# A change to a kernel

A Trainium2 kernel in raw Bass. Each change is traced through the code before it is run; then its result is given, and at the end why.

## The inputs

From the reference program:

~~~python
D_MODEL = 1024
BATCH = 1
SEQ = 512
DEPTH = 1
CTX_LEN = 256
GRID_W = 64
RET_W = D_MODEL // 2
RET_HEADS = 4
RET_HEAD_DIM = RET_W // RET_HEADS
FOURIER_W = D_MODEL - RET_W
FOURIER_GROUPS = 4
FOURIER_GROUP_DIM = FOURIER_W // FOURIER_GROUPS
MIX_W = RET_W + FOURIER_W
IN_W = 4 * RET_W + FOURIER_W
D_FF = ((8 * D_MODEL // 3 + 127) // 128) * 128
CONV_WIDTH = 3
CHUNK = 128
ROPE_BASE = 10000.0
NORM_EPS = 1e-6
N_MOD = 6
CONV_WIDTH_2 = D_MODEL // 2
CONV_KERNEL = 31
N_HEADS = 8
HEAD_DIM = 64
ATT_WIDTH = N_HEADS * HEAD_DIM
N_BRANCH = 2
D_FF_2 = -(-8 * D_MODEL // (3 * 256)) * 256
IN_COLS = 2 * CONV_WIDTH_2 + 3 * ATT_WIDTH + N_BRANCH * D_MODEL
Q_BLOCK = 128
EPS = 1e-6
_drawn_inputs = setup_inputs
def setup_inputs(seed=0):
    out = dict(first_inputs(seed))
    for name, value in second_inputs(seed + 1).items():
        if name != "x":
            out[name + "_2"] = value
    return out
def setup_inputs(seed=0):
    import zlib
    import numpy as np
    out = dict(_drawn_inputs(seed))
    spreads = {}
    factors = {'conv_b': 5.012,
     'pre_mix_g_2': 5.974,
     'post_mix_g_2': 6.766,
     'pre_ffn_g_2': 16.84,
     'post_ffn_g_2': 29.122,
     'conv_b_2': 8.0,
     'conv_ln_g_2': 29.369,
     'conv_ln_b_2': 28.141}
    for name, (base, spread) in spreads.items():
        noise = np.random.default_rng([zlib.crc32(name.encode()), seed]).standard_normal(out[name].shape)
        drawn = base * np.exp(spread * noise) if base else spread * noise
        out[name] = __import__('jax').numpy.asarray(drawn.astype(out[name].dtype))
    for name, factor in factors.items():
        out[name] = (out[name] * factor).astype(out[name].dtype)
    return out
~~~

## The kernel

This version passes the check below. Parts that the changes do not touch are left out, as marked.

~~~python
from contextlib import ExitStack
import numpy as np
import concourse.bass as bass
from concourse import mybir
P = 128
D, L, LC = 1024, 512, 256
KT = D // P
TT, TC = L // P, LC // P
HEADS, HD = 4, 128
RET = HEADS * HD
GROUPS = 4
FF = ((8 * D // 3 + 127) // 128) * 128
FT = FF // P
ROW = 64
NH2, HD2 = 8, 64
CW = 512
CT = CW // P
# ... lines 18 to 21 left out
C_KV, C_Q, C_F, C_DFT, C_G = 0, 4, 6, 8, 10
C_OUT = 12
C_UP = 16
C_DOWN = C_UP + FT
C_U = C_DOWN + 12
C_K2, C_V2, C_Q2, C_GATES = C_U + 4, C_U + 6, C_U + 8, C_U + 10
C_MERGE = C_GATES + 8
C_O = C_MERGE + 4
C_UP2 = C_O + 4
C_DOWN2 = C_UP2 + FT
# ... lines 32 to 38 stand in the diff
        ("cw2", TAPS * CT), ("cb2", CT), ("lng", CT), ("lnb", CT), ("dec", 2 * HEADS), ("mpos", 2 * TC)]
# ... lines 40 to 52 left out
SHIFT_AT, SCALE_AT, GATE_AT = {1: 8, 2: 32, 3: 56}, {1: 16, 2: 40, 3: 64}, {0: 0, 1: 24, 2: 48, 3: 72}
SP_AT = (0, P, 3 * P, 6 * P)
BAND = L + (TT - 1) * P
def build(nc, weights, ada, x_t, ctx_t, vecs, rope, band, pos, csd, masks, out):
    F, R = mybir.dt.float32, mybir.dt.float32r
    ALU, ACT = mybir.AluOpType, mybir.ActivationFunctionType
    mult, add, sub = ALU.mult, ALU.add, ALU.subtract
    stack = ExitStack()
    with stack:
        KB = 1024
        base = [(nc.sbuf_base + 31) // 32 * 32]
        def fix(name, shape, dt=F):
            size = int(np.prod(shape[1:])) * 4
            t = nc.alloc_sbuf_tensor_at(name, shape, dt, offset=base[0])
            base[0] += (size + 31) // 32 * 32
            return t
        def over(name, shape, at, dt=F):
            return nc.alloc_sbuf_tensor_at(name, shape, dt, offset=int(at))
        xT = fix("xT", [P, KT, L])
        H0 = base[0]
        hH, hL = fix("hH", [P, KT, L], R), fix("hL", [P, KT, L], R)
        raw = fix("raw", [P, 2, CH])
        WH, WL = fix("WH", [P, 2, CH], R), fix("WL", [P, 2, CH], R)
        ada_half = fix("ada_half", [P, 2, CH // 2])
        vec = fix("vec", [P, NV])
        ones = fix("ones", [P, P])
        csil = fix("csil", [P, KT, 2])
        csil2 = fix("csil2", [P, KT])
        rstd = fix("rstd", [P, L])
        scratch = fix("scratch", [P, 2, L])
        ada_acc = fix("ada_acc", [P, 2, 256])
        mod0 = fix("mod0", [P, 16, 2])
        mod = fix("mod", [P, 2 * ADA_LATER])
        gm = fix("gm", [P, 2, KT])
        gp = fix("gp", [P, KT])
        lg = fix("lg", [P, 3, 2 * HEADS])
        eps = fix("eps", [P, 1])
        ident2 = fix("ident2", [2, 2])
        zeta = fix("zeta", [P, 2, HEADS, TC])
        U = base[0]
# ... lines 93 to 97 left out
        tmp0 = over("tmp0", [P, 4, L], U + 32 * KB)
        kctmp = over("kctmp", [P, 2, 256], U + 40 * KB)
        sH, sL = over("sH", [P, 2, HEADS, P], U + 48 * KB, R), over("sL", [P, 2, HEADS, P], U + 52 * KB, R)
        hcH, hcL = over("hcH", [P, KT, LC], U + 56 * KB, R), over("hcL", [P, KT, LC], U + 64 * KB, R)
# ... lines 102 to 106 left out
        vcH, vcL = over("vcH", [P, TC, 256], U + 80 * KB, R), over("vcL", [P, TC, 256], U + 82 * KB, R)
        ropeT = over("ropeT", [P, 2, L], U + 84 * KB)
# ... lines 109 to 115 stand in the diff
        comb = over("comb", [P, L], U + 75.5 * KB)
        oT = over("oT", [P, HEADS, L], U + 77.5 * KB)
        fH, fL = over("fH", [P, GROUPS, L], U, R), over("fL", [P, GROUPS, L], U + 8 * KB, R)
# ... lines 119 to 121 left out
        tmp1 = over("tmp1", [P, 4, L], U)
# ... lines 123 to 134 left out
        spF = over("spF", [P, 2, L], H0 + 24 * KB)
# ... lines 136 to 142 stand in the diff
            def __getattr__(self, name):
# ... lines 144 to 150 left out
        def v(name, i, n=1):
            return vec[:, VAT[name] + i:VAT[name] + i + n]
        def step(n, of):
            return 1 if n < of - 1 else 17 - of
# ... lines 155 to 162 left out
            def link(self, ins):
                self.n += 1
                ins.then_inc(self.sem, 1)
                self.eng.wait_ge(self.sem, self.n if self.extra is None else self.extra + self.n)
# ... lines 167 to 172 left out
        def _(sp):
# ... lines 174 to 191 left out
            def load_chunk(c, slot):
                sp.wait_ge(s.lo_done, c - 1)
                sp.dma_start(raw[:, slot, :], weights[c]).then_inc(raw_in[slot], 16)
# ... lines 195 to 198 left out
            def load_job(a):
                for j in range(2):
                    load_half_job(a, j)
            job = 1
            for c in range(2, C_UP + 3):
# ... lines 204 to 227 stand in the diff
            sp.dma_start(mask_in[:, :, :], masks).then_inc(s.mask_in, 16)
            with sp.Fori((C_MERGE + 2) // 2, N_CHUNKS // 2) as i:
# ... lines 230 to 236 left out
        def _(pool):
# ... lines 238 to 240 left out
        def _(act):
            A = nc.scalar.activation
            own = Chain(act, s.act_own)
            def split_hi(c, slot, first=False):
                act.wait_ge(raw_in[slot], c * 8 + 16 - 8 * slot)
# ... lines 246 to 264 stand in the diff
                    act.wait_ge(s.csq_used, k - 1)
                A(scratch[:, k % 2, 0:LC], ctxT[:, k, :], ACT.Square).then_inc(s.csq_ready, 1)
            def squares_of_x(m):
                for k in range(KT):
# ... lines 269 to 271 left out
                            act.wait_ge(s.csq_used, KT)
# ... lines 273 to 286 stand in the diff
            act.wait_ge(s.lg_ready, 1)
            for d in range(2):
                for h in range(HEADS):
                    A(zeta[:, d, h, :], v("mpos", d * TC, TC), ACT.Exp,
                      scale=lg[:, 0, d * HEADS + h:d * HEADS + h + 1]).then_inc(s.zeta_exp, 1)
            act.wait_ge(s.csd_in, 16)
            A(csdH[:, :], csd_in[:, :], ACT.Copy).then_inc(s.csd_hi, 1)
            split_hi(0, 0, True)
            for q in range(4):
# ... lines 296 to 307 stand in the diff
                    act.wait_ge(summed, i - 1)
                A(tmp[0:64, i % 2, :], pb[64:128, :], ACT.Copy)
                A(tmp[64:128, i % 2, :], pb[0:64, :], ACT.Copy).then_inc(swapped, 1)
                act.wait_ge(summed, i + 1)
                A(dst[:, head, :], tmp[:, 2 + i % 2, :], ACT.Copy).then_inc(hi, 1)
# ... lines 313 to 316 left out
            for p in range(2):
# ... lines 318 to 332 left out
                act.wait_ge(s.mm_done, done(2 * p + 1, 2, 3))
                A(vcH[:, :, :], bank[2][:, :].rearrange("p (t e) -> p t e", t=2), ACT.Copy).then_inc(s.vc_hi, 1)
            for p in range(2):
                split_hi(C_Q + p + 1, 1 - p)
                for n in range(2):
# ... lines 338 to 367 stand in the diff
                    i = 2 * g + n
                    if g == GROUPS:
# ... lines 370 to 379 left out
            for p in range(2):
                split_hi(C_G + p + 1, 1 - p)
                for n in range(2):
                    i = 2 * p + n
                    act.wait_ge(s.mm_done, done(C_G + p, n, 2))
                    if i >= 2:
                        act.wait_ge(s.mix_lo, GROUPS + i - 1)
                    A(scratch[:, i % 2, :], bank[n][:, :], ACT.Silu).then_inc(s.g_silu, 1)
                    act.wait_ge(s.g_mul, i + 1)
# ... lines 389 to 411 stand in the diff
                            split_hi(c0 + 3 * p + j + 1, (3 * p + j + 1) % 2)
# ... lines 413 to 431 stand in the diff
            split_hi(C_UP + 1, 1)
            with act.Fori(0, FT // 2) as i:
                for j in range(2):
                    for x, tmp in enumerate((tA, tB)):
                        act.wait_ge(s.mm_done, 32 * i + done(C_UP + j, x, 2))
# ... lines 437 to 455 left out
            for c0, ready in ((C_K2, s.k2_hi), (C_V2, s.v2_hi), (C_Q2, s.q2_hi)):
                for i in range(4):
# ... lines 458 to 466 left out
                    else:
                        A(q2H[:, i, :], bank[i][:, :], ACT.Copy, scale=HD2 ** -0.5).then_inc(ready, 1)
            for p in range(8):
                split_hi(C_GATES + p + 1, (p + 1) % 2)
                for n in range(2):
# ... lines 472 to 478 stand in the diff
                w = P * (i % 4 + 1)
# ... lines 480 to 489 left out
            for i in range(4 * NH2 + 5):
# ... lines 491 to 500 left out
                if i >= 8 and i % 4 == 0:
# ... lines 502 to 504 left out
                    A(q2H[r:r + 64, h // 2, :], bank[4 + h % 2][r:r + 64, :], ACT.Copy).then_inc(s.o2_hi, 1)
            for k in range(CT):
                act.wait_ge(s.ln_center, k + 1)
                if k >= 2:
# ... lines 509 to 515 stand in the diff
                A(cH[:, k, :], cacc[:, k, :], ACT.Copy).then_inc(s.c_hi, 1)
# ... lines 517 to 533 left out
        def _(dve):
            V = nc.vector
            TT_, TS, STT = V.tensor_tensor, V.tensor_scalar, V.scalar_tensor_tensor
# ... lines 537 to 540 left out
            def ada_half_job(a, slot, half, c_col):
                dve.wait_ge(ada_in[half], 16 * a + 16)
                for k in range(4):
                    w = ada_half[:, half, 256 * k:256 * k + 256]
                    if half == k == 0:
                        ins = TS(ada_acc[:, slot, :], w, c_col(0), None, mult)
                    else:
                        ins = STT(ada_acc[:, slot, :], w, c_col(4 * half + k), ada_acc[:, slot, :], mult, add)
                    if k < 3:
                        own.link(ins)
                    else:
                        ins.then_inc(s.ada_read, 1)
                        dve.wait_ge(s.ada_read, 2 * a + (half + 1))
            def ada_job(a, slot, c_col, first=False):
                if not first:
                    dve.wait_ge(s.ada_summed, a - 1)
                for half in range(2):
                    ada_half_job(a, slot, half, c_col)
            ada_next = [0]
            def ada_now():
# ... lines 561 to 580 stand in the diff
            own.link(TS(lg[:, 0, :], dec, 0.0, None, ALU.min))
            dve.wait_ge(s.lg_ln, 1)
            own.link(TT_(lg[:, 0, :], lg[:, 0, :], lg[:, 1, :], sub))
            TS(lg[:, 1, :], lg[:, 0, :], -1.0, None, mult)
            TS(lg[:, 2, :], lg[:, 0, :], float(L + 1), None, mult).then_inc(s.lg_ready, 1)
            dve.wait_ge(s.zeta_exp, 2 * HEADS)
            own.link(TS(zeta[:, :, :, :], zeta[:, :, :, :], HD ** -0.5, None, mult))
            dve.wait_ge(s.csd_hi, 1)
            TT_(csdL[:, :], csd_in[:, :], csdH[:, :], sub).then_inc(s.csd_lo, 1)
            split_lo(0, 0)
            dve.wait_ge(s.mod0_done, 4)
            for j in range(2):
                b3 = bank[4][:, 0:32].rearrange("p (n j) -> p n j", j=2)
# ... lines 594 to 607 stand in the diff
                    dve.wait_ge(s.rope_in, 16)
# ... lines 609 to 647 left out
            for p in range(2):
# ... lines 649 to 652 left out
                if p == 0:
# ... lines 654 to 694 stand in the diff
                for n in range(2):
# ... lines 696 to 714 left out
            def post_gain(m):
                at = GATE_AT[m]
                own.link(TT_(gp[:, :], mod[:, at:at + KT], v(f"p{m}", 0, KT), mult))
# ... lines 718 to 727 stand in the diff
                if m == 3:
                    return
# ... lines 730 to 738 stand in the diff
                    split_lo(c0 + p + 1, (p + 1) % 2)
                    for _ in range(jobs):
# ... lines 741 to 744 left out
            def down_phase(m, c0, free0, skip):
                post_gain(m)
                for p in range(4):
                    for j in range(3):
# ... lines 749 to 769 stand in the diff
                for j in range(2):
# ... lines 771 to 779 left out
                    for x, (t, b, w) in enumerate(views):
                        STT(t[:, :, 0:ROW - 1], b[:, :, 1:ROW], vec[:, bass.ds(2 * i + w + 4 * FT, 1)],
                            t[:, :, 0:ROW - 1], mult, add).then_inc(s.bank_free, 1)
                    split_lo(2 * i + (C_UP + j + 2), j)
                    dve.wait_ge(s.bank_free, 4 * i + (B_UP + 2 * j + 2))
                    dve.wait_ge(s.ffn_silu, 2 * i + (j + 1))
                    TT_(tB[:, j, :], tA[:, j, :], tB[:, j, :], mult).then_inc(s.ffn_mul, 1)
                    if j == 0:
                        dve.wait_ge(s.ada_summed, i + JOBS_UP)
                    ada_half_job(i + JOBS_UP, 1, j, lambda k: csil2[:, k:k + 1])
                    dve.wait_ge(s.ffn_hi, 2 * i + (j + 1))
# ... lines 791 to 801 stand in the diff
                    o = conv_n[0]
# ... lines 803 to 805 left out
                    shift, k = divmod(o, CT)
# ... lines 807 to 861 left out
            own.link(TS(rstd[:, :], bank[6][:, :], 1.0 / CW, None, mult))
# ... lines 863 to 869 stand in the diff
                dve.wait_ge(s.c_hi, k + 1)
                TT_(cL[:, k, :], cacc[:, k, :], cH[:, k, :], sub).then_inc(s.c_lo, 1)
# ... lines 872 to 896 left out
        def _(pe):
# ... lines 898 to 906 left out
            def project(o, slot, n, src_h, src_l, ks, start=True, stop=True, ready=None):
                for x, (kb, k) in enumerate(ks):
                    if ready is not None:
                        pe.wait_ge(ready[0], ready[1] + k + 1)
                    wh, wl = wblock(slot, kb, P * n, P * n + P)
                    ins = mm3(o, wh, wl, src_h[:, k, :], src_l[:, k, :], start and x == 0, stop and x == len(ks) - 1)
                return ins
            ALL = [(k, k) for k in range(KT)]
            ada_next = [0]
            def ada_sum(a, slot, col):
                pe.wait_ge(s.ada_read, 2 * a + 2)
                for j in range(2):
                    ins = mm(bank[7][:, col(j)], ada_acc[:, slot, P * j:P * j + P], ones[:, 0:1], start=True, stop=True,
                             skip_group_check=True)
                ins.then_inc(s.ada_summed, 1)
            def ada_now():
                a = ada_next[0] - 1
# ... lines 924 to 930 stand in the diff
                pe.wait_ge(ready, count)
                ins = mm(bank[b][:, 0:width], ones[:, :], src, start=(n == 0), stop=(n == of - 1))
                ins.then_inc(final if n == of - 1 and final is not None else done_s, 1)
# ... lines 934 to 1011 left out
            for p in range(2):
                have(C_Q + p)
                for n in range(2):
# ... lines 1015 to 1018 left out
                    project(bank[n][:, :], p, n, hH, hL, ALL).then_inc(s.mm_done, step(n, 2))
                if p == 0:
# ... lines 1021 to 1026 stand in the diff
                if i < TT * HEADS:
                    h, j = divmod(i, TT)
                    if i >= 2:
                        pe.wait_ge(s.a_mul, i - 1)
# ... lines 1031 to 1033 left out
                if i >= 2:
                    h, j = divmod(i - 2, TT)
                    pe.wait_ge(s.a_lo, i - 1)
                    if j == 0 and h >= 2:
                        pe.wait_ge(s.o_sum, h - 1)
# ... lines 1039 to 1049 stand in the diff
                    for d in range(2):
# ... lines 1051 to 1070 stand in the diff
                        for half in range(2):
                            ts = slice(P * (2 * n + half), P * (2 * n + half) + P)
# ... lines 1073 to 1091 left out
            for p in range(2):
                have(C_G + p)
                for n in range(2):
                    if p:
                        pe.wait_ge(s.g_silu, n + 1)
                    else:
# ... lines 1098 to 1107 stand in the diff
                    mm(bank[5][:, :], ones[:, :], scratch[:, k % 2, :], start=(k == 0), stop=(k == KT - 1))\
# ... lines 1109 to 1111 left out
            def out_phase(m, c0, free0, src_h, src_l, ready, jobs=0):
                for p in range(4):
                    have(c0 + p)
                    for n in range(2):
# ... lines 1116 to 1118 left out
                        else:
# ... lines 1120 to 1130 stand in the diff
                for p in range(4):
                    for j in range(3):
# ... lines 1133 to 1135 left out
                        for n in range(2):
# ... lines 1137 to 1139 left out
                            ins = project(bank[t % 4][:, :], c % 2, n, GH, GL, ks, j == 0, j == 2,
                                          ready=(ready, 0) if p == 0 and n == 0 else None)
                            if j == 2:
# ... lines 1143 to 1155 stand in the diff
            out_phase(0, C_OUT, B_OUT, mixH, mixL, None, 1)
            with pe.Fori(0, FT // 2) as i:
# ... lines 1158 to 1169 left out
            for i in range(4):
                have(C_U + i)
                for x in range(2):
# ... lines 1173 to 1178 stand in the diff
                    if n == 0:
# ... lines 1180 to 1269 left out
def col(i, width=P):
# ... lines 1271 to 1273 left out
    def put(c, w, cols, at=0):
# ... lines 1275 to 1332 left out
    decays = np.concatenate([np.asarray(ret_decay_fwd)[0], np.asarray(ret_decay_bwd)[0]])
# ... lines 1334 to 1352 left out
~~~

## The check

Each version is built for the chip and then run in the instruction-level simulator with its race detector on. The run must end, and the outputs must be finite and agree with the reference within bounds. A version can fail by a data race, a semaphore race, a deadlock, NaN or inf, wrong values, a read of memory that it has not written, or a refusal by the build. The simulator fills memory that was never written with NaN and refuses most reads of bytes that still belong to an earlier tile.

## Change 1, to the kernel above

~~~diff
--- before.py
+++ after.py
@@ -32,7 +32,7 @@
 N_CHUNKS = C_DOWN2 + 12
 ADA_FIRST = 8
 ADA_LATER = 40
-JOBS_UP = 18
+JOBS_UP = 14
 JOBS_DOWN = JOBS_UP + FT // 2
 VECS = [("c", KT), ("cc", KT), ("c2", KT), ("b_ada", 48), ("b_ada2", 48), ("g0", KT), ("p0", KT), ("g1", KT),
         ("p1", KT), ("g2", KT), ("p2", KT), ("g3", KT), ("p3", KT), ("cw", 3 * 2 * FT), ("cb", 2 * FT),
@@ -109,7 +109,8 @@
         bandT = over("bandT", [P, BAND], U + 88 * KB)
         posT = over("posT", [P, L], U + 91.5 * KB)
         csdH, csdL = over("csdH", [P, 256], U + 93.5 * KB, R), over("csdL", [P, 256], U + 94.5 * KB, R)
-        decay = over("decay", [P, BAND], U + 56 * KB)
+        decay = (over("decay0", [P, BAND], U + 56 * KB), over("decay1", [P, BAND], U + 96 * KB))
+        sqacc = over("sqacc", [P, L], U + 99.5 * KB)
         xi = over("xi", [P, 2, L], U + 59.5 * KB)
         aF = over("aF", [P, 2, L], U + 63.5 * KB)
         aH, aL = over("aH", [P, 2, L], U + 67.5 * KB, R), over("aL", [P, 2, L], U + 71.5 * KB, R)
@@ -136,7 +137,7 @@
         atF = over("atF", [P, 2, L], H0 + 28 * KB)
         mask_in = over("mask_in", [P, 4, P], H0 + 28 * KB)
         cH, cL = over("cH", [P, CT, L], H0, R), over("cL", [P, CT, L], H0 + 8 * KB, R)
-        assert U + 96 * KB <= nc.sbuf_usable_end, (U, nc.sbuf_usable_end)
+        assert U + 101.5 * KB <= nc.sbuf_usable_end, (U, nc.sbuf_usable_end)
         bank = [stack.enter_context(nc.psum_tensor(f"bank{i}", [P, 512], F)) for i in range(8)]
         sems = {}
         class Sems:
@@ -204,24 +205,23 @@
                 load_chunk(c, c % 2)
                 if c == 2 or c - 2 in (C_DFT + 1, C_G):
                     continue
-                for _ in range(5 if c - 2 == C_F else 1):
-                    load_job(job)
-                    job += 1
-            assert job == 19, job
+                load_job(job)
+                job += 1
+            assert job == JOBS_UP + 1, job
             load_chunk(C_UP + 3, 1)
             with sp.Fori(0, FT // 2) as i:
                 for j in range(2):
                     load_chunk(2 * i + (C_UP + 4 + j), j)
                     load_half_job(i + JOBS_UP + 1, j)
             load_job(JOBS_DOWN + 1)
-            with sp.Fori(0, 4) as i:
+            with sp.Fori(0, 6) as i:
                 for j in range(2):
                     load_chunk(2 * i + (C_DOWN + 4 + j), j)
                     load_job(2 * i + (JOBS_DOWN + 2 + j))
-            load_chunk(C_DOWN + 12, 0)
+            load_chunk(C_DOWN + 16, 0)
             load_job(ADA_LATER - 1)
-            load_chunk(C_DOWN + 13, 1)
-            with sp.Fori((C_DOWN + 14) // 2, (C_MERGE + 2) // 2) as i:
+            load_chunk(C_DOWN + 17, 1)
+            with sp.Fori((C_DOWN + 18) // 2, (C_MERGE + 2) // 2) as i:
                 for j in range(2):
                     load_chunk(2 * i + j, j)
             sp.wait_ge(s.mm_done, 16 * C_MERGE)
@@ -246,19 +246,20 @@
                 if not first:
                     act.wait_ge(s.mm_done, 16 * c - 16)
                 A(WH[:, slot, :], raw[:, slot, :], ACT.Copy).then_inc(s.hi_done, 1)
-            def norm_hi(m, tmp, hi, width, mul_s, aff_s, done_s, shift, gain):
+            def norm_hi(m, tmp, hi, width, mul_s, done_s, shift):
                 for k in range(KT):
-                    t = tmp[:, k % 4, 0:width]
-                    if k % 2 == 0:
-                        act.wait_ge(mul_s, m * KT + k + 1)
-                        own.link(A(t, t, ACT.Identity, bias=shift(k), scale=gain(k)))
-                    else:
-                        act.wait_ge(aff_s, m * (KT // 2) + k // 2 + 1)
-                    A(hi[:, k, :], t, ACT.Copy).then_inc(done_s, 1)
+                    act.wait_ge(mul_s, m * KT + k + 1)
+                    A(hi[:, k, :], tmp[:, k % 4, 0:width], ACT.Identity, bias=shift(k)).then_inc(done_s, 1)
+            def inverse_root(to, mean_of, scale, ready):
+                own.link(A(to, mean_of, ACT.Ln, bias=eps[:, :], scale=scale))
+                A(to, to, ACT.Exp, scale=-0.5).then_inc(ready, 1)
+            def pin_ln_exp():
+                act.preload_act_table_set("natural_log_exp_and_others")
             act.wait_ge(s.vec_in, 16)
             A(csil[:, :, 0], v("c", 0, KT), ACT.Silu).then_inc(s.csil_ready, 1)
             A(csil[:, :, 1], v("cc", 0, KT), ACT.Silu).then_inc(s.csil_ready, 1)
             A(csil2[:, :], v("c2", 0, KT), ACT.Silu).then_inc(s.csil_ready, 1)
+            pin_ln_exp()
             act.wait_ge(s.ctx_in, 16)
             for k in range(KT):
                 if k >= 2:
@@ -273,14 +274,14 @@
                     else:
                         act.wait_ge(s.x_new, (m - 1) * KT + k + 1)
                         if k < 2:
-                            act.wait_ge(s.ysq_used, m * KT)
+                            act.wait_ge(s.ystat_done, m)
                     if k >= 2:
                         act.wait_ge(s.xsq_used, m * KT + k - 1)
                     A(scratch[:, k % 2, :], xT[:, k, :], ACT.Square).then_inc(s.xsq_ready, 1)
             squares_of_x(0)
             act.wait_ge(s.csq_used, KT)
             act.wait_ge(s.eps_ready, 1)
-            A(rstd[:, 0:LC], bank[6][:, 0:LC], ACT.Sqrt, bias=eps[:, :], scale=1.0 / D).then_inc(s.croot_ready, 1)
+            inverse_root(rstd[:, 0:LC], bank[6][:, 0:LC], 1.0 / D, s.croot_ready)
             act.wait_ge(s.lg_abs, 1)
             own.link(A(lg[:, 1, :], lg[:, 1, :], ACT.Exp))
             A(lg[:, 1, :], lg[:, 1, :], ACT.Ln, bias=1.0).then_inc(s.lg_ln, 1)
@@ -296,12 +297,11 @@
                 act.wait_ge(s.mod0_sum, 2 * q + 2)
                 A(m0row[:, 4 * P * q:4 * P * (q + 1)], bank[q][0:2, :], ACT.Copy).then_inc(s.mod0_row, 1)
             act.wait_ge(s.mod0_ready, 2)
-            norm_hi(0, tmp0, hcH, LC, s.cnorm_mul, s.cnorm_aff, s.hc_hi, lambda k: mod0[:, k, 1:2],
-                    lambda k: gm[:, 1, k:k + 1])
+            norm_hi(0, tmp0, hcH, LC, s.cnorm_mul, s.hc_hi, lambda k: mod0[:, k, 1:2])
             act.wait_ge(s.cnorm_mul, KT)
             act.wait_ge(s.xsq_used, KT)
-            A(rstd[:, :], bank[5][:, :], ACT.Sqrt, bias=eps[:, :], scale=1.0 / D).then_inc(s.xroot_ready, 1)
-            norm_hi(0, tmp0, hH, L, s.norm_mul, s.norm_aff, s.h_hi, lambda k: mod0[:, k, 0:1], lambda k: gm[:, 0, k:k + 1])
+            inverse_root(rstd[:, :], bank[5][:, :], 1.0 / D, s.xroot_ready)
+            norm_hi(0, tmp0, hH, L, s.norm_mul, s.h_hi, lambda k: mod0[:, k, 0:1])
             def rope_tile(i, tmp, pb, dst, head, done, swapped, summed, hi):
                 act.wait_ge(s.mm_done, done)
                 if i >= 2:
@@ -338,30 +338,49 @@
                     rope_tile(2 * p + n, qtmp, bank[n], qH, 2 * p + n, done(C_Q + p, n, 2), s.q_swap, s.q_sum, s.q_hi)
                 if p == 0:
                     states_hi(1)
-            for h in range(HEADS):
+            pin_ln_exp()
+            def decays(h):
                 act.wait_ge(s.decay_arg, h + 1)
-                A(decay[:, :], decay[:, :], ACT.Exp).then_inc(s.decay_ready, 1)
+                A(decay[h % 2][:, :], decay[h % 2][:, :], ACT.Exp).then_inc(s.decay_ready, 1)
+            def token_decays(h):
                 if h:
                     act.wait_ge(s.cross_read, h)
                 A(xi[:, 0, :], posT[:, :], ACT.Exp, scale=lg[:, 0, h:h + 1]).then_inc(s.xi_ready, 1)
                 A(xi[:, 1, :], posT[:, :], ACT.Exp, scale=lg[:, 1, HEADS + h:HEADS + h + 1],
                   bias=lg[:, 2, HEADS + h:HEADS + h + 1]).then_inc(s.xi_ready, 1)
-                for j in range(TT):
-                    i = TT * h + j
-                    act.wait_ge(s.a_mul, i + 1)
-                    if i >= 2:
-                        act.wait_ge(s.pv_done, i - 1)
-                    A(aH[:, i % 2, :], aF[:, i % 2, :], ACT.Copy).then_inc(s.a_hi, 1)
+            def o_square(h):
                 act.wait_ge(s.o_sum, h + 1)
                 A(scratch[:, 1, :], oT[:, h, :], ACT.Square).then_inc(s.osq_ready, 1)
+            def o_root(h):
                 act.wait_ge(s.ostat_done, h + 1)
-                A(scratch[:, 0, :], bank[1][:, :], ACT.Sqrt, bias=eps[:, :], scale=1.0 / HD).then_inc(s.oroot_ready, 1)
+                if h:
+                    act.wait_ge(s.o_norm, h)
+                inverse_root(rstd[:, :], bank[1][:, :], 1.0 / HD, s.oroot_ready)
+            decays(0)
+            token_decays(0)
+            for i in range(TT * HEADS):
+                h, j = divmod(i, TT)
+                act.wait_ge(s.a_mul, i + 1)
+                if i >= 2:
+                    act.wait_ge(s.pv_done, i - 1)
+                A(aH[:, i % 2, :], aF[:, i % 2, :], ACT.Copy).then_inc(s.a_hi, 1)
+                if j == 1 and h < HEADS - 1:
+                    decays(h + 1)
+                if j == 1 and h:
+                    o_square(h - 1)
+                if j == 3 and h < HEADS - 1:
+                    token_decays(h + 1)
+                if j == 3 and h:
+                    o_root(h - 1)
+            o_square(HEADS - 1)
             for p in range(2):
                 split_hi(C_F + p + 1, 1 - p)
                 for n in range(2):
                     i = 2 * p + n
                     act.wait_ge(s.mm_done, done(C_F + p, n, 2))
-                    A(fH[:, i, :], bank[n][:, :], ACT.Copy).then_inc(s.f_hi, 1)
+                    A(fH[:, i, :], bank[2 + n][:, :], ACT.Copy).then_inc(s.f_hi, 1)
+                    if i == 0:
+                        o_root(HEADS - 1)
             split_hi(C_DFT + 1, 1)
             for g in range(GROUPS + 1):
                 for n in range(2):
@@ -389,23 +408,26 @@
                     A(mixH[:, i, :], scratch[:, i % 2, :], ACT.Copy).then_inc(s.mix_hi, 1)
             def out_squares(m, n, done_at):
                 act.wait_ge(s.mm_done, done_at)
-                if n >= 2:
-                    act.wait_ge(s.ysq_used, m * KT + n - 1)
+                if n >= 3:
+                    act.wait_ge(s.ysq_used, 6 * m + n - 2)
                 elif m == 0:
                     act.wait_ge(s.mix_lo, KT)
                 elif m == 2:
                     act.wait_ge(s.mg_lo, KT)
-                A(scratch[:, n % 2, :], bank[n % 4][:, :], ACT.Square).then_inc(s.ysq_ready, 1)
+                to = sqacc[:, :] if n == 0 else scratch[:, n % 2, :]
+                A(to, bank[n % 4][:, :], ACT.Square).then_inc(s.ysq_ready, 1)
             def out_root(m):
-                act.wait_ge(s.ysq_used, (m + 1) * KT)
-                A(rstd[:, :], bank[4][:, :], ACT.Sqrt, bias=eps[:, :], scale=1.0 / D).then_inc(s.root_ready, 1)
+                act.wait_ge(s.ystat_done, m + 1)
+                inverse_root(rstd[:, :], bank[4][:, :], 1.0 / D, s.root_ready)
             def out_norm_square(m, c0):
+                pin_ln_exp()
                 for p in range(4):
                     split_hi(c0 + p + 1, (p + 1) % 2)
                     for n in range(2):
                         out_squares(m, 2 * p + n, done(c0 + p, n, 2))
                 out_root(m)
             def down_square(m, c0, skip):
+                pin_ln_exp()
                 for p in range(4):
                     for j in range(3):
                         if 3 * p + j != skip:
@@ -413,19 +435,17 @@
                     for n in range(2):
                         out_squares(m, 2 * p + n, done(c0 + 3 * p + 2, n, 2))
                 out_root(m)
-            def shift_gain(m):
-                at = SHIFT_AT[m]
-                return lambda k: mod[:, at + k:at + k + 1], lambda k: gm[:, 0, k:k + 1]
             def x_root(m):
                 act.wait_ge(s.xsq_used, (m + 1) * KT)
                 if m:
                     act.wait_ge(s.x_new, m * KT)
-                A(rstd[:, :], bank[5][:, :], ACT.Sqrt, bias=eps[:, :], scale=1.0 / D).then_inc(s.xroot_ready, 1)
+                inverse_root(rstd[:, :], bank[5][:, :], 1.0 / D, s.xroot_ready)
             def next_norm(m):
                 squares_of_x(m)
                 x_root(m)
                 act.wait_ge(s.gm_ready, m)
-                norm_hi(m, tmp1, hH, L, s.norm_mul, s.norm_aff, s.h_hi, *shift_gain(m))
+                at = SHIFT_AT[m]
+                norm_hi(m, tmp1, hH, L, s.norm_mul, s.h_hi, lambda k: mod[:, at + k:at + k + 1])
             out_norm_square(0, C_OUT)
             next_norm(1)
             act.preload_act_table(ACT.Silu)
@@ -472,7 +492,7 @@
                     i = 2 * p + n
                     act.wait_ge(s.mm_done, done(C_GATES + p, n, 2))
                     A(gates[:, i, :], bank[i % 4][:, :], ACT.Sigmoid).then_inc(s.gate_sig, 1)
-            act.preload_act_table_set("natural_log_exp_and_others")
+            pin_ln_exp()
             act.wait_ge(s.mask_in, 16)
             A(maskR[:, :, :], mask_in[:, :, :], ACT.Copy).then_inc(s.mask_ready, 1)
             def attn_exp(i):
@@ -509,7 +529,7 @@
                     act.wait_ge(s.lnsq_used, k - 1)
                 A(scratch[:, k % 2, :], cacc[:, k, :], ACT.Square).then_inc(s.lnsq_ready, 1)
             act.wait_ge(s.lnvar_done, 1)
-            A(rstd[:, :], bank[5][:, :], ACT.Sqrt, bias=eps[:, :], scale=1.0 / CW).then_inc(s.lnroot_ready, 1)
+            inverse_root(rstd[:, :], bank[5][:, :], 1.0 / CW, s.lnroot_ready)
             for k in range(CT):
                 act.wait_ge(s.ln_mul, k + 1)
                 own.link(A(cacc[:, k, :], cacc[:, k, :], ACT.Silu, scale=v("lng", k), bias=v("lnb", k)))
@@ -561,20 +581,17 @@
                 a = ada_next[0]
                 ada_next[0] += 1
                 ada_job(a, a % 2, (lambda k: csil[:, k, 0:1]) if a < 16 else (lambda k: csil2[:, k:k + 1]), a < 2)
-            def norm_lo(m, tmp, src, width, hi, lo, shift, gain, mul_s, aff_s, hi_s, lo_s):
+            def norm_lo(m, tmp, src, width, hi, lo, shift, gain, mul_s, hi_s, lo_s):
                 for k in range(KT + 2):
                     if k < KT:
-                        t = tmp[:, k % 4, 0:width]
                         if k >= 4:
                             dve.wait_ge(lo_s, m * KT + k - 3)
-                        TT_(t, src[:, k, :], rstd[:, 0:width], mult).then_inc(mul_s, 1)
-                        if k % 2:
-                            dve.wait_ge(mul_s, m * KT + k + 1)
-                            TS(t, t, gain(k), shift(k), mult, add).then_inc(aff_s, 1)
+                        STT(tmp[:, k % 4, 0:width], src[:, k, :], gain(k), rstd[:, 0:width], mult, mult)\
+                            .then_inc(mul_s, 1)
                     if k >= 2:
                         q = k - 2
                         dve.wait_ge(hi_s, m * KT + q + 1)
-                        TT_(lo[:, q, :], tmp[:, q % 4, 0:width], hi[:, q, :], sub).then_inc(lo_s, 1)
+                        STT(lo[:, q, :], tmp[:, q % 4, 0:width], shift(q), hi[:, q, :], add, sub).then_inc(lo_s, 1)
             dve.wait_ge(s.vec_in, 16)
             dec = v("dec", 0, 2 * HEADS)
             STT(lg[:, 1, :], dec, -1.0, dec, mult, ALU.min).then_inc(s.lg_abs, 1)
@@ -594,14 +611,12 @@
                 own.link(TT_(mod0[:, :, j], b3[:, :, j], v("b_ada", 0, 16), add))
                 STT(gm[:, j, :], mod0[:, 8:16, j], 1.0, v("g0", 0, KT), add, mult).then_inc(s.mod0_ready, 1)
             dve.wait_ge(s.croot_ready, 1)
-            own.link(V.reciprocal(rstd[:, 0:LC], rstd[:, 0:LC]))
             dve.wait_ge(s.xsq_used, KT)
             norm_lo(0, tmp0, ctxT, LC, hcH, hcL, lambda k: mod0[:, k, 1:2], lambda k: gm[:, 1, k:k + 1],
-                    s.cnorm_mul, s.cnorm_aff, s.hc_hi, s.hc_lo)
+                    s.cnorm_mul, s.hc_hi, s.hc_lo)
             dve.wait_ge(s.xroot_ready, 1)
-            own.link(V.reciprocal(rstd[:, :], rstd[:, :]))
             norm_lo(0, tmp0, xT, L, hH, hL, lambda k: mod0[:, k, 0:1], lambda k: gm[:, 0, k:k + 1],
-                    s.norm_mul, s.norm_aff, s.h_hi, s.h_lo)
+                    s.norm_mul, s.h_hi, s.h_lo)
             def rope_tile(i, tmp, pb, hi, lo, head, done_at, swapped, summed, hi_s, lo_s):
                 dve.wait_ge(s.mm_done, done_at)
                 if i == 0:
@@ -654,41 +669,63 @@
                     states_lo(1)
                 ada_now()
             dve.wait_ge(s.band_in, 16)
-            for h in range(HEADS):
-                own.link(TS(decay[:, :], bandT[:, :], lg[:, 1, HEADS + h:HEADS + h + 1], None, mult))
-                STT(decay[:, :], bandT[:, :], lg[:, 0, h:h + 1], decay[:, :], mult, ALU.min).then_inc(s.decay_arg, 1)
-                dve.wait_ge(s.decay_ready, h + 1)
-                for j in range(TT + 1):
-                    i = TT * h + j
-                    if j < TT:
-                        dve.wait_ge(s.s_done, i + 1)
-                        if i >= 2:
-                            dve.wait_ge(s.a_lo, i - 1)
-                        at = (TT - 1 - j) * P
-                        STT(aF[:, i % 2, :], bank[4 + i % 2][:, :], HD ** -0.5, decay[:, at:at + L], mult, mult)\
-                            .then_inc(s.a_mul, 1)
-                    if j:
-                        dve.wait_ge(s.a_hi, i)
-                        TT_(aL[:, (i - 1) % 2, :], aF[:, (i - 1) % 2, :], aH[:, (i - 1) % 2, :], sub)\
-                            .then_inc(s.a_lo, 1)
+            def decay_args(h):
+                if h >= 2:
+                    dve.wait_ge(s.a_mul, TT * (h - 1))
+                own.link(TS(decay[h % 2][:, :], bandT[:, :], lg[:, 1, HEADS + h:HEADS + h + 1], None, mult))
+                STT(decay[h % 2][:, :], bandT[:, :], lg[:, 0, h:h + 1], decay[h % 2][:, :], mult, ALU.min)\
+                    .then_inc(s.decay_arg, 1)
+            def cross(h):
                 dve.wait_ge(s.cross_done, h + 1)
                 dve.wait_ge(s.xi_ready, 2 * h + 2)
+                if h:
+                    dve.wait_ge(s.o_sum, h)
                 TT_(comb[:, :], bank[2][:, :], xi[:, 0, :], mult)
                 TT_(scratch[:, 0, :], bank[3][:, :], xi[:, 1, :], mult).then_inc(s.cross_read, 1)
+            def cross_sum(h):
                 dve.wait_ge(s.cross_read, h + 1)
                 own.link(TT_(comb[:, :], comb[:, :], scratch[:, 0, :], add))
+            def o_add(h):
                 dve.wait_ge(s.pv_done, TT * h + TT)
                 TT_(oT[:, h, :], bank[6 if h % 2 == 0 else 0][:, :], comb[:, :], add).then_inc(s.o_sum, 1)
+            def o_scale(h):
                 dve.wait_ge(s.oroot_ready, h + 1)
-                own.link(V.reciprocal(scratch[:, 0, :], scratch[:, 0, :]))
-                TT_(oT[:, h, :], oT[:, h, :], scratch[:, 0, :], mult).then_inc(s.o_norm, 1)
-                ada_now()
+                TT_(oT[:, h, :], oT[:, h, :], rstd[:, :], mult).then_inc(s.o_norm, 1)
+            decay_args(0)
+            for i in range(TT * HEADS + 1):
+                h, j = divmod(i, TT)
+                if i < TT * HEADS:
+                    if j == 0:
+                        dve.wait_ge(s.decay_ready, h + 1)
+                    dve.wait_ge(s.s_done, i + 1)
+                    if i >= 2:
+                        dve.wait_ge(s.a_lo, i - 1)
+                    at = (TT - 1 - j) * P
+                    STT(aF[:, i % 2, :], bank[4 + i % 2][:, :], HD ** -0.5, decay[h % 2][:, at:at + L], mult, mult)\
+                        .then_inc(s.a_mul, 1)
+                if i:
+                    dve.wait_ge(s.a_hi, i)
+                    TT_(aL[:, (i - 1) % 2, :], aF[:, (i - 1) % 2, :], aH[:, (i - 1) % 2, :], sub)\
+                        .then_inc(s.a_lo, 1)
+                if j == 0 and h < HEADS - 1:
+                    decay_args(h + 1)
+                if j == 0 and h >= 2:
+                    o_scale(h - 2)
+                if j == 1 and h:
+                    o_add(h - 1)
+                if j == 2:
+                    cross(h)
+                if j == 3:
+                    cross_sum(h)
+            o_add(HEADS - 1)
             for p in range(2):
                 split_lo(C_F + p + 1, 1 - p)
                 for n in range(2):
                     i = 2 * p + n
                     dve.wait_ge(s.f_hi, i + 1)
-                    TT_(fL[:, i, :], bank[n][:, :], fH[:, i, :], sub).then_inc(s.f_lo, 1)
+                    TT_(fL[:, i, :], bank[2 + n][:, :], fH[:, i, :], sub).then_inc(s.f_lo, 1)
+                    if i == 0:
+                        o_scale(HEADS - 1)
                 ada_now()
             split_lo(C_DFT + 1, 1)
             for g in range(GROUPS + 1):
@@ -718,10 +755,15 @@
             def out_tile(m, n):
                 dve.wait_ge(s.ysq_ready, m * KT + n + 1)
                 TS(yT[:, n, :], bank[n % 4][:, :], gp[:, n:n + 1], None, mult).then_inc(s.bank_free, 1)
+                if 1 <= n < KT - 1:
+                    if n > 1:
+                        dve.wait_ge(s.ysq_used, 6 * m + n - 1)
+                    TT_(sqacc[:, :], sqacc[:, :], scratch[:, n % 2, :], add).then_inc(s.ysq_used, 1)
             def add_and_norm(m, free0):
                 dve.wait_ge(s.root_ready, m + 1)
-                own.link(V.reciprocal(rstd[:, :], rstd[:, :]))
                 dve.wait_ge(s.bank_free, free0 + KT)
+                if m == 0:
+                    modulation(13, 8, 24, 2)
                 for k in range(KT):
                     own.link(TT_(yT[:, k, :], yT[:, k, :], rstd[:, :], mult))
                     TT_(xT[:, k, :], xT[:, k, :], yT[:, k, :], add).then_inc(s.x_new, 1)
@@ -730,9 +772,8 @@
                 at = SCALE_AT[m + 1]
                 STT(gm[:, 0, :], mod[:, at:at + KT], 1.0, v(f"g{m + 1}", 0, KT), add, mult).then_inc(s.gm_ready, 1)
                 dve.wait_ge(s.xroot_ready, m + 2)
-                own.link(V.reciprocal(rstd[:, :], rstd[:, :]))
                 norm_lo(m + 1, tmp1, xT, L, hH, hL, lambda k: mod[:, SHIFT_AT[m + 1] + k:SHIFT_AT[m + 1] + k + 1],
-                        lambda k: gm[:, 0, k:k + 1], s.norm_mul, s.norm_aff, s.h_hi, s.h_lo)
+                        lambda k: gm[:, 0, k:k + 1], s.norm_mul, s.h_hi, s.h_lo)
             def out_phase(m, c0, free0, jobs=0):
                 post_gain(m)
                 for p in range(4):
@@ -749,21 +790,19 @@
                         if 3 * p + j != skip:
                             split_lo(c0 + 3 * p + j + 1, (3 * p + j + 1) % 2)
                         a = JOBS_DOWN + 3 * p + j
-                        if m == 1 and a < ADA_LATER:
+                        if m == 1:
                             ada_job(a, (a + 1) % 2, lambda k: csil2[:, k:k + 1])
                     out_tile(m, 2 * p)
-                    if m == 1 and p == 3:
-                        dve.wait_ge(s.ada_summed, ADA_LATER)
-                        own.link(TT_(mod[:, 32:80], bank[7][:, 32:80], v("b_ada2", 0, 48), add))
                     out_tile(m, 2 * p + 1)
                 add_and_norm(m, free0)
-            dve.wait_ge(s.ada_summed, 13)
-            TT_(mod[:, 0:24], bank[7][:, 0:24], v("b_ada", 16, 24), add).then_inc(s.mod_read, 1)
-            dve.wait_ge(s.mod_read, 1)
+            def modulation(summed, a, b, read):
+                dve.wait_ge(s.ada_summed, summed)
+                bias = v("b_ada", 16 + a, b - a) if b <= 32 else v("b_ada2", a - 32, b - a)
+                TT_(mod[:, a:b], bank[7][:, a:b], bias, add).then_inc(s.mod_read, 1)
+                dve.wait_ge(s.mod_read, read)
+            modulation(9, 0, 8, 1)
             out_phase(0, C_OUT, B_OUT, 1)
             assert ada_next[0] == JOBS_UP, ada_next
-            dve.wait_ge(s.ada_summed, 17)
-            TT_(mod[:, 24:32], bank[7][:, 24:32], v("b_ada", 40, 8), add).then_inc(s.mod_read, 1)
             split_lo(C_UP + 1, 1)
             with dve.Fori(0, FT // 2) as i:
                 own.enter(i, 2 * (2 + 3))
@@ -791,11 +830,17 @@
                     TT_(GL[:, bass.ds(2 * i + j, 1), :], tB[:, j:j + 1, :], GH[:, bass.ds(2 * i + j, 1), :], sub)\
                         .then_inc(s.ffn_lo, 1)
             own.leave(FT // 2)
+            modulation(JOBS_DOWN - 1, 24, 32, 3)
+            modulation(JOBS_DOWN - 1, 32, 48, 4)
             down_phase(1, C_DOWN, B_DOWN, 0)
             for i in range(4):
                 split_lo(C_U + i + 1, (i + 1) % 2)
                 dve.wait_ge(s.u_sig, i + 1)
                 TT_(uT[:, i, :], bank[2 * (i % 2)][:, :], scratch[:, i % 2, :], mult).then_inc(s.bank_free, 2)
+                a = JOBS_DOWN + 12 + i
+                if a < ADA_LATER:
+                    ada_job(a, (a + 1) % 2, lambda k: csil2[:, k:k + 1])
+            modulation(ADA_LATER, 48, 80, 5)
             conv_n = [0]
             def conv_taps(count):
                 for _ in range(count):
@@ -863,7 +908,6 @@
             for k in range(CT):
                 TT_(cacc[:, k, :], cacc[:, k, :], rstd[:, :], sub).then_inc(s.ln_center, 1)
             dve.wait_ge(s.lnroot_ready, 1)
-            own.link(V.reciprocal(rstd[:, :], rstd[:, :]))
             for k in range(CT):
                 TT_(cacc[:, k, :], cacc[:, k, :], rstd[:, :], mult).then_inc(s.ln_mul, 1)
             for k in range(CT):
@@ -924,7 +968,7 @@
                 ada_next[0] += 1
                 if a < 0:
                     return
-                if a == 13:
+                if a == 9:
                     pe.wait_ge(s.mod_read, 1)
                 ada_sum(a, a % 2, lambda j: slice(2 * a + j, 2 * a + j + 1))
             def stat(b, src, width, ready, count, done_s, n, of, final):
@@ -1021,6 +1065,11 @@
                     pe.wait_ge(s.kc_lo, 4)
                     states(1)
                 ada_now()
+            def o_stat(h):
+                pe.wait_ge(s.osq_ready, h + 1)
+                if h:
+                    pe.wait_ge(s.oroot_ready, h)
+                mm(bank[1][:, :], ones[:, :], scratch[:, 1, :], start=True, stop=True).then_inc(s.ostat_done, 1)
             pe.wait_ge(s.q_lo, 4)
             pe.wait_ge(s.state_lo, 2)
             for i in range(TT * HEADS + 2):
@@ -1039,11 +1088,7 @@
                     hs = slice(P * h, P * h + P)
                     mm3(bank[6 if h % 2 == 0 else 0][:, :], vH[:, j, hs], vL[:, j, hs], aH[:, (i - 2) % 2, :],
                         aL[:, (i - 2) % 2, :], j == 0, j == TT - 1).then_inc(s.pv_done, 1)
-                    if j == TT - 1:
-                        pe.wait_ge(s.osq_ready, h + 1)
-                        mm(bank[1][:, :], ones[:, :], scratch[:, 1, :], start=True, stop=True).then_inc(s.ostat_done, 1)
-                        ada_now()
-                if i < TT * HEADS and i % TT == 3:
+                if i < TT * HEADS and i % TT == 0:
                     h = i // TT
                     if h:
                         pe.wait_ge(s.cross_read, h)
@@ -1051,20 +1096,25 @@
                         ins = mm3(bank[2 + d][:, :], sH[:, d, h, :], sL[:, d, h, :], qH[:, h, :], qL[:, h, :],
                                   True, True)
                     ins.then_inc(s.cross_done, 1)
+                if TT <= i < TT * HEADS and i % TT == 3:
+                    o_stat(i // TT - 1)
             for p in range(2):
                 have(C_F + p)
                 for n in range(2):
                     if p:
                         pe.wait_ge(s.f_lo, n + 1)
                     else:
-                        pe.wait_ge(s.o_norm, HEADS)
-                    project(bank[n][:, :], p, n, hH, hL, ALL).then_inc(s.mm_done, step(n, 2))
+                        pe.wait_ge(s.cross_read, HEADS)
+                    project(bank[2 + n][:, :], p, n, hH, hL, ALL).then_inc(s.mm_done, step(n, 2))
+                    if p == n == 0:
+                        o_stat(HEADS - 1)
                 ada_now()
             have(C_DFT + 1)
             pe.wait_ge(s.csd_lo, 1)
-            pe.wait_ge(s.f_lo, GROUPS)
+            pe.wait_ge(s.oroot_ready, HEADS)
             for g in range(GROUPS + 1):
                 if g < GROUPS:
+                    pe.wait_ge(s.f_lo, g + 1)
                     for n in range(2):
                         if g:
                             pe.wait_ge(s.fc_lo, 2 * (g - 1) + n + 1)
@@ -1098,10 +1148,11 @@
                         pe.wait_ge(s.fc_lo, 2 * GROUPS)
                     project(bank[n][:, :], p, n, hH, hL, ALL).then_inc(s.mm_done, step(n, 2))
                 ada_now()
-            def out_stat(m, n):
-                pe.wait_ge(s.ysq_ready, m * KT + n + 1)
-                mm(bank[4][:, :], ones[:, :], scratch[:, n % 2, :], start=(n == 0), stop=(n == KT - 1))\
-                    .then_inc(s.ysq_used, 1)
+            def out_stat(m):
+                pe.wait_ge(s.ysq_used, 6 * m + 6)
+                mm(bank[4][:, :], ones[:, :], sqacc[:, :], start=True, stop=False)
+                pe.wait_ge(s.ysq_ready, (m + 1) * KT)
+                mm(bank[4][:, :], ones[:, :], scratch[:, 1, :], start=False, stop=True).then_inc(s.ystat_done, 1)
             def x_stats(m):
                 for k in range(KT):
                     pe.wait_ge(s.xsq_ready, m * KT + k + 1)
@@ -1120,11 +1171,9 @@
                             pe.wait_ge(s.g_silu, 4)
                         project(bank[t % 4][:, :], p % 2, n, src_h, src_l, ALL, ready=ready)\
                             .then_inc(s.mm_done, step(n, 2))
-                        if t:
-                            out_stat(m, t - 1)
                     for _ in range(jobs):
                         ada_now()
-                out_stat(m, KT - 1)
+                out_stat(m)
                 if m < 3:
                     x_stats(m + 1)
             def down_phase(m, c0, free0, ready):
@@ -1143,13 +1192,11 @@
                                 ins.then_inc(s.mm_done, step(n, 2))
                             elif n == 1:
                                 ins.then_inc(s.mm_done, 16)
-                            if j == 0 and t >= 2:
-                                out_stat(m, t - 2)
                         if m == 1:
                             a = JOBS_DOWN - 1 + 3 * p + j
+                            pe.wait_ge(s.mod_read, 4)
                             ada_sum(a, (a + 1) % 2, lambda jj: slice(2 * a + jj, 2 * a + jj + 1))
-                out_stat(m, KT - 2)
-                out_stat(m, KT - 1)
+                out_stat(m)
                 if m < 3:
                     x_stats(m + 1)
             pe.wait_ge(s.mix_lo, KT)
@@ -1173,6 +1220,8 @@
                     free(B_U + 2 * i + x)
                     project(bank[2 * (i % 2) + x][:, :], i % 2, x, hH, hL, ALL,
                             ready=(s.h_lo, 2 * KT) if i == x == 0 else None).then_inc(s.mm_done, step(x, 2))
+                a = JOBS_DOWN + 11 + i
+                ada_sum(a, (a + 1) % 2, lambda jj: slice(2 * a + jj, 2 * a + jj + 1))
             for c0, free0 in ((C_K2, B_K2), (C_V2, B_V2), (C_Q2, B_Q2)):
                 for i in range(4):
                     c, n = c0 + i // 2, i % 2
~~~

### Trace

1. Hunks in order.
   - `JOBS_UP` goes 18 to 14; `JOBS_DOWN` becomes 25 (FT = 22).
   - `decay` becomes two buffers; `sqacc` is new at U+99.5 KB; the bound is raised to U+101.5 KB.
   - SP: ada jobs and weight chunks are re-paced.
   - ACT: `norm_hi` loses `aff_s`/`gain`; `inverse_root` (Ln, Exp) replaces Sqrt; the head loop is pipelined; F reads banks 2 and 3; `out_squares` uses `sqacc`.
   - DVE: `norm_lo` uses STT with a gain pointer; all reciprocals and their `own.link` go; heads are pipelined; squares are summed in `sqacc`; `modulation` reads bank 7 in five pieces.
   - PE: `o_stat`, `out_stat`, banks 2/3 for F, ada sums moved into the U phase.

2. SP job count. `range(2, 19)` has 17 trips. Skipped are c = 2, 11 and 12, leaving 14 jobs, so job ends at 15 = `JOBS_UP + 1`. The UP loop loads 15..25, then 26, then six trips give 27..38, then 39. Chunks run 42..53, 54, 55, then 56..69. The assert holds and each of the 40 jobs is loaded once.

3. Does a job arrive before its use in DOWN? Step s uses job 25+s. From s = 2 it is loaded behind chunk 40+s, which needs `lo_done` 39+s, reached by the split at step s-1. In the U phase job 39 follows chunk 54, which needs `lo_done` 53, met by `split_lo(52)` at i = 1; job 39 is read at i = 2. No cycle appears here.

4. Bank 7. `modulation(9, 0, 8, 1)` reads after nine sums, and PE holds a = 9 on `mod_read` 1. The second read needs 13 sums. PE reaches a = 13 only beyond `x_stats(1)`, which needs `x_new`, issued after that read. The third and fourth need 24 sums, and PE waits `mod_read` 4 before a = 24. Each read is fenced. Slot parity also agrees: job 13 is in slot 1, job 25 in slot 0.

5. Which conditioning vector does each job use? `ada_now` uses `csil` for `a < 16` and `csil2` otherwise, and `mod[:, 24:32]` takes its bias from `b_ada`. Job a fills columns 2a and 2a+1, so jobs 14 and 15 fill 28..31, half of the first block's `GATE_AT[1]`. The unchanged UP line is `ada_half_job(i + JOBS_UP, 1, j, lambda k: csil2[:, k:k + 1])`. With 18 it began beyond 16. With 14, trips i = 0 and 1 handle jobs 14 and 15 with `csil2`. The second block's c is drawn separately, so those gates are wrong. This is a finite-value fault, met at the end of phase 1.

6. Space. CH is 2048, since `ada_half` rows hold 4 × 256. The six 16 KiB buffers and the 8 KiB one come to 106496 bytes. The printed small buffers add about 11.3 KiB (508 printed vec columns, some list entries unseen). Adding 101.5 KiB gives near 217 KiB plus the base. The former version already needed near 211 KiB, so this build's end is not the 208 KiB figure. The exact end is not shown, so no refusal is established. `decay1` is 896 × 4 = 3584 bytes, ending exactly at 99.5 KB, where `sqacc` starts.

7. Head pipeline. `o_add(h-1)` at i = 4h+1 waits `pv_done` 4h, issued by PE at the same i. ACT squares at j = 1 after `o_sum`, PE runs `o_stat` at i%4 = 3, and ACT roots at j = 3. `o_root(2)` waits `o_norm` 2, given by `o_scale(1)` at i = 12. For scratch 0, `cross(h)` waits `o_sum` h, which follows the previous sum of `comb`. `decay_args(2)` waits `a_mul` 4, covering head 0's readers. The loop does not lock up. DFT's destination banks are left out, so the weaker `f_lo` wait there cannot be judged.

8. `sqacc`. Tile 0 goes to `sqacc`, tiles 1..6 are added with six `ysq_used` increments, and tile 7 stays in scratch 1. The write of tile 3 waits 6m+1, that of tile 7 waits 6m+5. PE waits 6m+6 and then `ysq_ready`. Sound for m = 0 and m = 1.

9. Removed waits on DVE. Each `own.link(V.reciprocal(...))` deleted ahead of a `norm_lo` call, behind `croot_ready` or `xroot_ready`, also made DVE wait for an instruction issued after the writer of `gm`. At the first norm the remaining order is:
   `STT(gm[:, j, :], ...).then_inc(s.mod0_ready, 1)` with j = 1 last, `dve.wait_ge(s.croot_ready, 1)`, `dve.wait_ge(s.xsq_used, KT)`, then in `norm_lo` at k = 0
   `STT(tmp[:, 0, 0:256], src[:, 0, :], gm[:, 1, 0:1], rstd[:, 0:256], mult, mult)`.

10. Does either surviving wait imply that the `gm` write has completed? `croot_ready` comes from ACT's `inverse_root` on bank 6, issued before ACT's `act.wait_ge(s.mod0_ready, 2)`. `xsq_used` comes from PE over ACT's squares of x, also issued before that wait. Neither depends on `gm`. DVE itself never waits on `mod0_ready`. Formerly the k = 0 gain was applied by ACT behind `mod0_ready`, while DVE's k = 1 gain came after the linked reciprocal.

11. Does queue order suffice? The Trainium skill's VectorE page states that the drain does not make a same-engine read-after-write safe: a [P,1] statistic used as the next op's per-partition scalar with no semaphore was read stale. This case is exactly that, a pointer scalar read directly behind its writer. The kernel links such pairs elsewhere, as in `own.link(TT_(mod0[:, :, j], ...))` before the STT that reads `mod0`.

12. The same gap recurs in `add_and_norm`: `gm` is written with `gm_ready`, then only `xroot_ready` is waited on. ACT's `x_root` comes before its `gm_ready` wait, so that does not order it either. `rstd` itself is covered by the root semaphores.

13. Ranking. The unordered `gm[:, 1, 0:1]` read lies in the context norm near the start, on every schedule. The `csil2` error of step 5 is certain too but appears only in the output comparison. The race detector should report the DVE write and read of `gm` first.

Verdict before the run: it fails with a data race (chance of passing: 3 in 100).

### Result

The version failed with a data race.

~~~text
RaceCondition: Single-core race (core 0)
READ(gm_65) without proper synchronization with prior op WRITE(gm_65) which is DVE instruction #12, but this READ is only synchronized with DVE instructions through #11.
Prior Instruction I-1999 : DVE TensorScalarPtr wait:S[dve_own]>=5 out=[dt.float32@gm_65_set+8:[[16, 128], [1, 8]]] in=[dt.float32@mod0_63_set+17:[[32, 128], [2, 8]], 1, dt.float32@vec_56_set+120:[[508, 128], [1, 8]]] op0=AluOpType.add reverse0=False op1=AluOpType.mult reverse1=False apply_transpose=False is_tensor_scalar_addr=False is_scalar_tensor_tensor=True is_tensor_tensor_scan=False negate_second_output=False  update:S[mod0_ready]++1
Current Instruction I-2002 : DVE TensorScalarPtr wait:S[xsq_used]>=8 out=[dt.float32@tmp0_79_set:[[2048, 128], [1, 256]]] in=[dt.float32@ctxT_90_set:[[2048, 128], [1, 256]], dt.float32@gm_65_set+8:[[16, 128], [1, 1]], dt.float32@rstd_60_set:[[512, 128], [1, 256]]] op0=AluOpType.mult reverse0=False op1=AluOpType.mult reverse1=False apply_transpose=False is_tensor_scalar_addr=False is_scalar_tensor_tensor=True is_tensor_tensor_scan=False negate_second_output=False  update:S[cnorm_mul]++1
~~~

## Trying a fix

Step 9 found it: DVE instruction #12, I-1999, writes `gm`; I-2002 reads it with only #11 ordered. Waits on `mod0_ready` and, for step 12, `gm_ready` must precede the reads. Step 5's `csil2` slip for jobs 14 and 15 needs a per-trip conditioning table.

~~~diff
--- before.py
+++ after.py
@@ -112,4 +112,5 @@
         decay = (over("decay0", [P, BAND], U + 56 * KB), over("decay1", [P, BAND], U + 96 * KB))
         sqacc = over("sqacc", [P, L], U + 99.5 * KB)
+        up_c = over("up_c", [P, KT * (FT // 2)], U + 96 * KB)
         xi = over("xi", [P, 2, L], U + 59.5 * KB)
         aF = over("aF", [P, 2, L], U + 63.5 * KB)
@@ -611,4 +612,5 @@
                 own.link(TT_(mod0[:, :, j], b3[:, :, j], v("b_ada", 0, 16), add))
                 STT(gm[:, j, :], mod0[:, 8:16, j], 1.0, v("g0", 0, KT), add, mult).then_inc(s.mod0_ready, 1)
+            dve.wait_ge(s.mod0_ready, 2)
             dve.wait_ge(s.croot_ready, 1)
             dve.wait_ge(s.xsq_used, KT)
@@ -772,4 +774,5 @@
                 at = SCALE_AT[m + 1]
                 STT(gm[:, 0, :], mod[:, at:at + KT], 1.0, v(f"g{m + 1}", 0, KT), add, mult).then_inc(s.gm_ready, 1)
+                dve.wait_ge(s.gm_ready, m + 1)
                 dve.wait_ge(s.xroot_ready, m + 2)
                 norm_lo(m + 1, tmp1, xT, L, hH, hL, lambda k: mod[:, SHIFT_AT[m + 1] + k:SHIFT_AT[m + 1] + k + 1],
@@ -804,4 +807,8 @@
             out_phase(0, C_OUT, B_OUT, 1)
             assert ada_next[0] == JOBS_UP, ada_next
+            for i in range(FT // 2):
+                c_of = csil[:, :, 0] if i + JOBS_UP < 16 else csil2[:, :]
+                ins = TS(up_c[:, KT * i:KT * i + KT], c_of, 1.0, None, mult)
+            own.link(ins)
             split_lo(C_UP + 1, 1)
             with dve.Fori(0, FT // 2) as i:
@@ -826,5 +833,5 @@
                     if j == 0:
                         dve.wait_ge(s.ada_summed, i + JOBS_UP)
-                    ada_half_job(i + JOBS_UP, 1, j, lambda k: csil2[:, k:k + 1])
+                    ada_half_job(i + JOBS_UP, 1, j, lambda k: up_c[:, bass.ds(KT * i + k, 1)])
                     dve.wait_ge(s.ffn_hi, 2 * i + (j + 1))
                     TT_(GL[:, bass.ds(2 * i + j, 1), :], tB[:, j:j + 1, :], GH[:, bass.ds(2 * i + j, 1), :], sub)\
~~~

Both new waits name increments that DVE has already issued, so they order the `gm` reads without a cycle. `up_c` holds 88 values in `decay1`'s space, which is dead after the heads, and its last write is linked. Risks are sixteen more register-held scalar offsets per pair of trips, an unseen tenant of that space, and a fault behind the first in the left-out DFT or attention lines, such as bank 7's reuse. Passing is somewhat more likely than not. Chance of passing: 66 in 100.

The patched version failed with a data race.

~~~text
RaceCondition: Single-core race (core 0)
WRITE(tmp0_79) without proper synchronization with prior op READ(tmp0_79) which is DVE instruction #26, but this WRITE is only synchronized with DVE instructions through #25.
Prior Instruction I-2027 : DVE TensorScalarPtr wait:S[hc_hi]>=6 out=[dt.float32r@hcL_84_set+1280:[[2048, 128], [1, 256]]] in=[dt.float32@tmp0_79_set+512:[[2048, 128], [1, 256]], dt.float32@mod0_63_set+11:[[32, 128], [1, 1]], dt.float32r@hcH_83_set+1280:[[2048, 128], [1, 256]]] op0=AluOpType.add reverse0=False op1=AluOpType.subtract reverse1=False apply_transpose=False is_tensor_scalar_addr=False is_scalar_tensor_tensor=True is_tensor_tensor_scan=False negate_second_output=False  update:S[hc_lo]++1
[cut]
~~~

### A second try, on top of the first

The first fault is gone: the run passes I-2002 and shows another that it hid. DVE writes `gm` at #12, so the context norm's products at k = 0, 1 are #13, #14; then k = 6, lo 4, k = 7, lo 5 are #23 to #26. I-2027 is #26, `hc_hi` 6, reading slot 1 of `tmp0`. The message is cut before the writer. By count it is the x norm's k = 1 product, the next write to slot 1. DVE waits `xroot_ready` 1, behind ACT's `cnorm_mul` 8, which reaches only #25, and k below 4 has no wait. The change deleted the reciprocal whose link ordered the last lo reads. A wait for `hc_lo` 8 covers slots 1, 2 and 3 at once. Later norms are ordered through `root_ready`.

~~~diff
--- before.py
+++ after.py
@@ -617,4 +617,5 @@
             norm_lo(0, tmp0, ctxT, LC, hcH, hcL, lambda k: mod0[:, k, 1:2], lambda k: gm[:, 1, k:k + 1],
                     s.cnorm_mul, s.hc_hi, s.hc_lo)
+            dve.wait_ge(s.hc_lo, KT)
             dve.wait_ge(s.xroot_ready, 1)
             norm_lo(0, tmp0, xT, L, hH, hL, lambda k: mod0[:, k, 0:1], lambda k: gm[:, 0, k:k + 1],
~~~

DVE has issued all eight `hc_lo` increments before the new wait, so it cannot lock up, and it orders every read of `tmp0` in the context norm before the x norm writes. The printed head, `sqacc` and `rstd` reuses each carry a wait by the same count. Left-out DFT, attention and bank 7 lines, and the new `up_c` offsets inside the loop, remain unproven, since the run stopped before them. Chance of passing: 68 in 100.

The patched version passed the check.

The run confirms the three waits and the `up_c` table together; no run tested the `gm_ready` wait or the table alone, and the patched version was not run on a chip. It cures the faults, keeping the change's pipelining and `JOBS_UP` of 14. The `hc_lo` wait also holds the x norm's k = 0 product, whose slot was already ordered. By the same count three DVE instructions stand between the read in the second message and the x norm's k = 1 product, so for a chip that wait may do no more than satisfy the check; no run here tells.

## Why change 1 failed

The rule comes from the message: a DVE read must be synchronised with an earlier DVE write of the same bytes. Before the change ACT applied the k = 0 gain behind `act.wait_ge(s.mod0_ready, 2)`, and DVE's k = 1 gain followed a linked reciprocal. The second message gives the same rule for a write after a read; the linked `V.reciprocal(rstd[:, :], rstd[:, :])` protected the slots there.

A chip could be harmed by the `gm` read too. The Trainium skill on VectorE reports stale reads of a [P,1] scalar from the directly preceding op without a semaphore, and sequencer waits put no DVE op between these two. How often this pair would read stale is not run.

The trace in hindsight. The forecast was right. Steps 9 to 11 decided it, and the message names their pair.

Step 6 is false in "some list entries unseen": the printed entries give 508 columns with 124 for `cw2`, and the message's `vec` row is 508. Its space doubt is settled, since the kernel built.

Step 11 overstates "This case is exactly that": the measured writer was `tensor_reduce`, while here it is a scalar-tensor-tensor op.

Steps 9 and 10 missed the `tmp0` reuse. In the context norm DVE last waits `hc_lo` 4 of 8, and `xroot_ready` covers only the fifth besides.

Step 5's fault, jobs 14 and 15 scaled by `csil2`, is absent from the patched version, which reads `up_c`. Its effect alone was not run. Step 7 left the DFT banks open; the patched version passed with the weaker `f_lo` wait unchanged.

To carry over. When a linked DVE instruction is deleted, list every earlier DVE write and read that its wait also covered. Check that each DVE read of bytes that an earlier DVE instruction wrote, scalar operands included, waits on its writer's own semaphore, or on one that implies it, or stands behind an explicit drain, and that each rewrite of a buffer is ordered in the same way after its last reads.
